# A change to a kernel

A Trainium2 kernel in raw Bass. Each change is traced through the code before it is run; then its result is given, and at the end why.

## The inputs

From the reference program:

~~~python
D_MODEL = 1024
BATCH = 1
SEQ = 512
DEPTH = 2
MEM_LEN = 256
DA_HEADS = 8
DA_HEAD_DIM = 64
DA_V_DIM = 2 * DA_HEAD_DIM
DA_WIDTH = DA_HEADS * DA_V_DIM
QK_WIDTH = DA_HEADS * 2 * DA_HEAD_DIM
LAMBDA_INIT_SCALE = 0.1
CONV_WIDTH = 512
CONV_K = 3
MEM_HEADS = 4
MEM_HEAD_DIM = 128
MEM_WIDTH = MEM_HEADS * MEM_HEAD_DIM
N_BRANCH = 3
ROPE_THETA = 10000.0
Q_BLOCK = 128
N_EXPERTS = 16
N_GROUPS = 4
EXPERTS_PER_GROUP = N_EXPERTS // N_GROUPS
TOP_K = 2
D_FF_EXPERT = 512
EXPERT_BLOCK = 128
LN_EPS = 1e-5
RMS_EPS = 1e-5
DEEPNORM_ALPHA = (2 * DEPTH) ** 0.25
DEEPNORM_BETA = (8 * DEPTH) ** -0.25
IN_SIZES = (QK_WIDTH, QK_WIDTH, DA_WIDTH, CONV_WIDTH, CONV_WIDTH, CONV_WIDTH, MEM_WIDTH, N_BRANCH * D_MODEL)
IN_COLS = sum(IN_SIZES)
IN_SPLITS = tuple(sum(IN_SIZES[:i + 1]) for i in range(len(IN_SIZES) - 1))
DEPTH_2 = 1
RWKV_WIDTH = D_MODEL // 2
RWKV_HEAD = 64
RWKV_HEADS = RWKV_WIDTH // RWKV_HEAD
DECAY_RANK = 64
AAA_RANK = 64
GATE_RANK = 128
LNX_EPS = 64e-5
def setup_inputs(seed=0):
    out = dict(first_inputs(seed))
    for name, value in second_inputs(seed + 1).items():
        if name != "x":
            out[name + "_2"] = value
    return out
def setup_inputs(seed=0):
    import zlib
    import numpy as np
    out = dict(_drawn_inputs(seed))
    spreads = {}
    factors = {'lambda_q1': 5.809,
     'lambda_q2': 4.24,
     'lambda_k2': 4.194,
     'diff_subln_g': 8.0,
     'router_bias': 6.678,
     'b_gate_2': 8.0,
     'rwkv_w2_2': 8.0,
     'rwkv_lnx_b_2': 4.518,
     's5_a_re_2': 200.0,
     's5_b_glu_2': 8.0,
     'ffn_conv_b_2': 3.472,
     's5_a_im_2': 34.576,
     's5_b_re_2': 47.888,
     's5_b_im_2': 47.624,
     's5_c_re_2': 47.864,
     's5_c_im_2': 48.096,
     's5_log_step_2': 37.2}
    for name, (base, spread) in spreads.items():
        noise = np.random.default_rng([zlib.crc32(name.encode()), seed]).standard_normal(out[name].shape)
        drawn = base * np.exp(spread * noise) if base else spread * noise
        out[name] = __import__('jax').numpy.asarray(drawn.astype(out[name].dtype))
    for name, factor in factors.items():
        out[name] = (out[name] * factor).astype(out[name].dtype)
    return out
~~~

## The kernel

This version passes the check below. Parts that the changes do not touch are left out, as marked.

~~~python
from contextlib import ExitStack, nullcontext
import math
import numpy as np
import concourse.bass as bass
from concourse import mybir
F32 = mybir.dt.float32
I32 = mybir.dt.int32
ALU = mybir.AluOpType
ACT = mybir.ActivationFunctionType
AX = mybir.AxisListType.X
P = 128
SEQ = 512
D = 1024
KT = D // P
TT = SEQ // P
# ... lines 16 to 19 left out
CONV = 512
CT = CONV // P
E_N = 16
# ... lines 23 to 30 left out
D_FF = 2816
FF_T = D_FF // P
# ... lines 33 to 39 stand in the diff
    same = chunk[:, None] == chunk[None, :]
    half = i % 64
    at, col = half[:, None], half[None, 0:64]
    near = at // 32 == col // 32
    tables = {
        "ident": np.eye(P),
        "ones": np.ones((P, P)),
        "ones_over_d": np.full((P, P), 1.0 / D),
        "head_ones": (i[:, None] // 64 == i[None, :] // 64),
# ... lines 49 to 56 stand in the diff
    rows = np.stack([np.broadcast_to(t % 32 != 0, (P, SEQ)), np.broadcast_to(t, (P, SEQ))], 1)
    inv_freq = (10000.0 ** (-np.arange(0, 64, 2) / 64)).astype(np.float32)
# ... lines 59 to 72 left out
        self.at, n = {}, 0
# ... lines 74 to 156 left out
def place_stream(names):
    slot, earlier, filled, kept = [], [], [], {}
    last, total, turn = [None] * (RING + 3), [0] * (RING + 3), 0
# ... lines 160 to 175 left out
        last[turn] = i
# ... lines 177 to 183 left out
        self.uses, self.of, self.turn = [0] * 8, {}, 0
    def plan(self, key, bank=None):
        if bank is None:
            bank, self.turn = self.turn, (self.turn + 1) % 8
        self.of[key] = (bank, self.uses[bank])
        self.uses[bank] += 1
    def bank(self, key):
        return self.ps[self.of[key][0]]
    def vacant(self, key):
        b, n = self.of[key]
        return self.free[b], n
    def full_sem(self, key):
        return self.full[self.of[key][0]]
    def made(self, key):
        b, n = self.of[key]
        return self.full[b], n + 1
    def free_sem(self, key):
        return self.free[self.of[key][0]]
    def read_done(self, key):
        b, n = self.of[key]
        return self.free[b], n + 1
class Tally:
    def __init__(self, sem):
        self.sem, self.base, self.made = sem, 0, 0
    def up(self):
        self.made += 1
        return self.sem
    def at(self, n):
        return self.sem, self.base + n
    def last(self):
        return self.sem, self.made
class Machine:
# ... lines 216 to 220 left out
        self.par = sb("par", [P, PARAMS.total])
# ... lines 222 to 253 left out
        self.slot_at, self.earlier, self.filled = place_stream(self.stream)
# ... lines 255 to 261 left out
    def c(self, name):
        return self.const[:, CONST_NAMES.index(name), :]
    def p(self, name, i=None):
        a, b = PARAMS.at[name]
        return self.par[:, a:b] if i is None else self.par[:, a + i:a + i + 1]
# ... lines 267 to 269 left out
    def tally(self, name):
        if name not in self.tallies:
            self.tallies[name] = Tally(self.sem(name))
        return self.tallies[name]
# ... lines 274 to 281 left out
        b, use = self.banks.of[key]
        self.last_uses[self.index[name]] = (self.banks.full[b], use + 1)
    def issue_weights(self, block):
        @block.sync
        def _(sp):
            static = {n: i for i, n in enumerate(static_names())}
            while self.issued < len(self.stream):
# ... lines 289 to 317 left out
                slot, full = self.ring[self.slot_at[i]], self.ring_full[self.slot_at[i]]
# ... lines 319 to 358 left out
        step = m.tally("dve_step")
# ... lines 360 to 371 left out
        act.activation(self.half, self.ang, ACT.Sin, scale=0.5).then_inc(m.tally("half_sine").up(), 1)
    def cosines(self, dve):
        m = self.m
        step = m.tally("dve_step")
# ... lines 376 to 393 left out
        m, exps, step = self.m, self.m.v[:, 50:54], self.m.tally("dve_step")
# ... lines 395 to 414 left out
def project(m, pe, key, w, col, kts=KT, rhs=None):
    rhs = rhs or (lambda k: m.XT[:, k, :])
    pe.wait_ge(*m.banks.vacant(key))
    bank = m.banks.bank(key)
    for k in range(kts):
        ins = pe.matmul(bank[:, :], w(k, col), rhs(k), start=k == 0, stop=k == kts - 1)
    ins.then_inc(m.banks.full_sem(key), 1)
def hold_clock(m, pe, bank, n):
    for _ in range(n):
        pe.matmul(bank[:, 0:P], m.c("ident"), m.c("ident"), start=True, stop=True)
# ... lines 425 to 440 left out
class SevenProducts:
    def __init__(self, m, x, token_sums):
        self.m, self.bk, self.x, self.T = m, m.banks, x, token_sums
# ... lines 444 to 447 left out
        for at, kind in enumerate("xzw"):
# ... lines 449 to 462 left out
        made, x, T = self.m.tally("token_sums"), lambda k, n: quarter(self.x, k, n), self.T
# ... lines 464 to 478 left out
        m, made, w, s = self.m, self.m.tally("weight_sums"), lambda p, k: self.w(n, p, k), lambda q: self.s(n, q)
# ... lines 480 to 492 left out
    def multiply(self, pe, n, tokens_left=False, pause=None, gap=lambda at: None):
        m, bk, T, x = self.m, self.bk, self.T, lambda k, h: quarter(self.x, k, h)
        name = self.names[n]
        weights, tokens = m.tally("weight_sums"), m.tally("token_sums")
        def product(kind, w, t, i, start):
            out, part = self.out(kind, n, i), slice(i * P, (i + 1) * P)
            for k in range(4):
                left, right = (t[:, k, part], w[:, k, :]) if tokens_left else (w[:, k, part], t[:, k, :])
                ins = pe.matmul(out, left, right, start=start and k == 0, stop=k == 3, skip_group_check=not start)
            return ins
        def first():
# ... lines 504 to 594 left out
        m, bk = self.m, self.bk
# ... lines 596 to 632 left out
    bk = m.banks
# ... lines 634 to 707 left out
        self.m, self.l, self.bk = m, l, m.banks
        self.keys = m.B[5][:, 4:6, :].rearrange("p a (b t) -> p (a b) t", b=2)
        self.values = [m.B[5][:, 6 + j, :] for j in range(2)]
    def plan(self):
        for j in range(6):
            self.bk.plan(("mk", self.l, j), self.BANK)
# ... lines 714 to 716 left out
        m, l, bk = self.m, self.l, self.bk
        j, first = (i // 4, 2 * (i % 4)) if i < 16 else (4 + (i - 16) // 8, (i - 16) % 8)
# ... lines 719 to 723 left out
        bank, slot = bk.bank(("mk", l, j)), m.slot_of(name)[:, :].rearrange("p (k n) -> p k n", k=8)
# ... lines 725 to 738 left out
        key = ("mk", self.l, j)
        act.wait_ge(*self.bk.made(key))
        bank = self.bk.bank(key)
        dest, made = (self.keys[:, j, :], bank[:, 0:MEM]) if j < 4 else (self.values[j - 4], bank[:, :])
        act.activation(dest, made, ACT.Copy).then_inc(self.bk.free_sem(key), 1)
def softmax_attention(m, l, kind, n_heads, comps, keys_of, score, values, out, scale, buf, mask, clear=False, beside=None):
    bk = m.banks
# ... lines 746 to 748 left out
    key = lambda what, *i: (kind + what, l, *i)
# ... lines 750 to 819 left out
        def finish(act, h):
            act.wait_ge(*bk.made(key("pv", h)))
            bank = bk.bank(key("pv", h))
            act.activation(out[:, h, :], bank[:, :], ACT.Copy).then_inc(bk.free_sem(key("pv", h)), 1)
# ... lines 824 to 908 left out
        rows = slice(64 * c, 64 * c + 64)
# ... lines 910 to 915 left out
    bk = m.banks
# ... lines 917 to 1029 left out
        self.col = [V[:, 16 * i:16 * i + 16] for i in range(15)]
# ... lines 1031 to 1042 left out
        step = m.tally("dve_step")
# ... lines 1044 to 1065 left out
        act.activation(sh, t2, ACT.Sin, scale=0.5).then_inc(m.tally("s5_prepared").up(), 1)
# ... lines 1067 to 1070 left out
        step = m.tally("dve_step")
# ... lines 1072 to 1117 left out
        step = m.tally("dve_step")
# ... lines 1119 to 1159 left out
    bk = m.banks
# ... lines 1161 to 1285 left out
    bk = m.banks
    R = m.B[5]
    at = [0]
# ... lines 1289 to 1298 left out
    first, second, both, rank = area(TT, E_N), area(TT, E_N), area(TT, E_N), area(TT, E_N)
# ... lines 1300 to 1305 left out
    in_front, one = area(TT, E_N), area(E_N)
# ... lines 1307 to 1598 left out
class CombineAndNorm:
    def __init__(self, m, l):
        self.m, self.l, self.bk = m, l, m.banks
        rows = lambda b: b[:, :, :].rearrange("p (t a) b -> p t (a b)", t=TT)
# ... lines 1603 to 1607 left out
    def plan(self):
        for q in range(TT):
            for h in range(2):
                self.bk.plan(("last", self.l, q, h), 2 * q + h)
        for j in range(KT):
            self.bk.plan(("fT", self.l, j), j)
# ... lines 1614 to 1619 left out
    def combine(self, dve):
        m, l, bk, step = self.m, self.l, self.bk, self.m.tally("dve_step")
        def gathered(q):
            rows, other = self.g[0][:, q, :], self.g[1][:, q, :]
# ... lines 1624 to 1632 left out
                dve.scalar_tensor_tensor(half, bk.bank(("last", l, q, h))[:, :], 1.0, half, ALU.mult, ALU.add,
                                         accum_out=self.total[:, q, h:h + 1]).then_inc(bk.free_sem(("last", l, q, h)), 1)
# ... lines 1635 to 1657 left out
        m, bk = self.m, self.bk
# ... lines 1659 to 1662 left out
        l, bk = self.l, self.bk
# ... lines 1664 to 1671 left out
    def spreads(self, act):
        m, step = self.m, self.m.tally("act_step")
# ... lines 1674 to 1679 left out
        for j in self.act_tiles:
            act.wait_ge(*self.bk.made(("fT", self.l, j)))
            act.activation(m.XT[:, j, :], self.bk.bank(("fT", self.l, j))[:, :], ACT.Identity, bias=self.shift[:, j:j + 1],
                           scale=self.gain[:, j:j + 1]).then_inc(self.bk.free_sem(("fT", self.l, j)), 1)
    def turn(self, pe):
        m, l, bk = self.m, self.l, self.bk
# ... lines 1686 to 1696 left out
def experts(m, l):
    bk = m.banks
# ... lines 1699 to 1711 left out
    with m.stage() as block:
# ... lines 1713 to 1724 left out
        def _(pe):
# ... lines 1726 to 1758 left out
            def gate_and_up(q):
# ... lines 1760 to 1762 left out
                for what, kind in (("g", "gate"), ("u", "up")):
                    pe.wait_ge(*m.landed((kind, l, n)))
                    slot = m.slot_of((kind, l, n))[:, :].rearrange("p (k f) -> p k f", k=8)
# ... lines 1766 to 1775 left out
            def down(q):
                n = order[q]
                pe.wait_ge(*m.landed(("down", l, n)))
                slot = m.slot_of(("down", l, n))[:, :].rearrange("p (k c) -> p k c", k=4)
# ... lines 1780 to 1896 left out
    def at(self, n):
        return self.sems[n % 2], self.base[n % 2] + 16 * (n // 2 + 1)
# ... lines 1899 to 1909 left out
        bk, key = self.m.banks, ("ms", self.tag)
# ... lines 1911 to 1913 left out
        act.activation(self.rstd, self.root, ACT.Exp, scale=-0.5).then_inc(self.ready.up(), 1)
    def multiply(self, pe, spare, ahead, middle, behind):
        m, bk, key = self.m, self.m.banks, ("ms", self.tag)
# ... lines 1917 to 1992 left out
def mixer(m):
    bk = m.banks
# ... lines 1995 to 2000 left out
    kk, bonus = m.B[5][:, 0:4, :], m.B[5][:, 4:8, :]
# ... lines 2002 to 2008 left out
    tok = lambda t: slice(t * P, (t + 1) * P)
    rows = lambda par: slice(64 * par, 64 * par + 64)
    hcol = lambda par, ct: slice(ct * P + 64 * par, ct * P + 64 * par + 64)
    heads = [(par, ct) for ct in range(4) for par in range(2)]
    fold = lambda t: t.rearrange("p (c t) -> p c t", t=P)
    A, Bh, Kh, Rh = kk, a, k, r
    pair = lambda b, i: b[:, i:i + 2, :].rearrange("p a (c t) -> p a c t", t=P)
    tokB, tokK, tokV = [m.B[0][:, 0, :], m.tmp[:, 3, :]], [m.B[0][:, 1, :], m.rt[:, :]], [m.B[0][:, 2, :], m.XT[:, 2, :]]
    by_head = lambda t: t.rearrange("p (h i) -> p h i", i=64)
    fresh = m.B[0][:, 4:6, :].rearrange("p k (h i) -> p k h i", i=64)
    power = [(fresh[:, 0], fresh[:, 1]), (by_head(m.B[0][:, 6, :]), by_head(m.B[0][:, 7, :]))]
    MkT, TTr = by_head(m.XT[:, 0, :]), by_head(m.XT[:, 1, :])
    W1, U = pair(m.XT, 4), pair(m.XT, 6)
# ... lines 2022 to 2024 left out
    yt, ysq = m.rotary[:, 0, :], m.rotary[:, 1, :]
    state = lambda n: m.state[:, (n + 7) % 8]
# ... lines 2027 to 2038 left out
    glu = m.B[4][:, 0:4, :]
    n_s = 16
    with m.stage() as block:
# ... lines 2042 to 2055 left out
        def plan(*key):
            bk.plan(key, RW_BANKS[turn[0] % len(RW_BANKS)])
            turn[0] += 1
        for j in range(CT):
            plan("bo", j)
        for tg in range(TT + 1):
            if tg < TT:
                for name in "ABK":
                    plan("tok", tg, name)
                for par in range(2):
                    plan("L", tg, par)
            for rnd in range(5):
                if tg < TT:
                    if rnd < 4:
# ... lines 2070 to 2079 stand in the diff
                if tg < TT and rnd == 2:
                    plan("tok", tg, "V")
# ... lines 2082 to 2085 left out
            if tg == TT:
                plan("glu", 3)
            if tg < TT:
                for par in range(2):
                    plan("u", tg, par)
# ... lines 2091 to 2098 stand in the diff
                plan("gb", tg - 1)
        for s in range(n_s):
# ... lines 2101 to 2107 left out
        def _(pe):
            def s5():
                for s in range(n_s + 2):
                    if s < n_s:
# ... lines 2112 to 2120 left out
                        for p in range(2):
                            pe.wait_ge(*bk.vacant(("bu", s, p)))
# ... lines 2123 to 2128 stand in the diff
                            pe.wait_ge(*bk.vacant(("sy", (s - 2) // 4)))
                        for i in range(2):
                            for o in (s - 3, s - 2):
                                part = slice(32 * (o % 4), 32 * (o % 4) + 32)
# ... lines 2133 to 2137 left out
            def feed():
                next(track, None)
# ... lines 2140 to 2176 left out
            for n in range(4):
                seven.multiply(pe, n, gap=lambda at: gap(n, at))
                if n == 0:
                    name = ("in2", 0, 4)
                    pe.wait_ge(*m.landed(name))
                    for j in (16, 17):
# ... lines 2183 to 2188 stand in the diff
                bank = bk.bank(("bo", j))
                pe.matmul(bank[:, :], m.c("head_ones"), bonus[:, j, :], start=True, stop=True).then_inc(bk.full_sem(("bo", j)), 1)
            pe.wait_ge(*bk.vacant(("sy", 0)))
            unread = bk.bank(("sy", 0))
            def gram(name, tg):
                left, right = grams[name]
# ... lines 2195 to 2222 left out
            def square_round(tg, rnd):
                if rnd == 0:
                    pe.wait_ge(*bk.vacant(("sq", tg, 0)))
                    hold_clock(m, pe, bk.bank(("sq", tg, 0)), 7)
                    pe.wait_ge(*bk.read_done(("L", tg, 0)))
                    pe.wait_ge(*bk.read_done(("L", tg, 1)))
# ... lines 2229 to 2232 left out
                M, MT = power[rnd % 2]
                if rnd < 4:
# ... lines 2235 to 2258 stand in the diff
                bank = bk.bank(("y", tg))
                pe.wait_ge(*bk.read_done(("rt", tg)))
                for ct in range(4):
                    for par in range(2):
                        out = bank[rows(par), ct * P:(ct + 1) * P]
# ... lines 2264 to 2271 left out
            def gate_products():
                pe.wait_ge(*m.landed(("glu", 0, 0)))
                pe.wait_ge(*m.tally("s5_gelu").at(4))
                for j in range(CT):
                    pe.wait_ge(*bk.vacant(("glu", j)))
                    for kt in range(CT):
                        ins = pe.matmul(bk.bank(("glu", j))[:, :], glu_w[:, kt, j * P:(j + 1) * P], u[:, kt, :], start=kt == 0, stop=kt == CT - 1)
                        if kt == CT - 1:
                            ins.then_inc(bk.full_sem(("glu", j)), 1)
                        yield
            gate_calls = gate_products()
            def fill(n):
                for _ in range(n):
# ... lines 2285 to 2292 stand in the diff
                if tg == TT - 1:
                    fill(2)
                else:
                    hold_clock(m, pe, bank, 5)
                pe.wait_ge(*m.tally("row_squares").at(tg + 1))
# ... lines 2298 to 2300 left out
                pe.wait_ge(*bk.vacant(("gb", tg)))
# ... lines 2302 to 2311 left out
                ins.then_inc(bk.full_sem(("gb", tg)), 1)
            def turned(tg, name, src):
                pe.wait_ge(*bk.vacant(("tok", tg, name)))
# ... lines 2315 to 2317 left out
                ins.then_inc(bk.full_sem(("tok", tg, name)), 1)
# ... lines 2319 to 2321 left out
            for tg in range(TT + 1):
                if tg < TT:
                    feed()
# ... lines 2325 to 2338 stand in the diff
                        if rnd == 0:
                            half_gram("MkT", tg)
# ... lines 2341 to 2346 left out
                        if rnd == 3:
                            for par in range(2):
                                pe.wait_ge(*bk.read_done(("MkT", tg, par)))
                            pe.wait_ge(*bk.read_done(("tok", tg, "V")))
# ... lines 2351 to 2362 left out
                if tg < TT:
                    pe.wait_ge(*bk.read_done(("mv", tg)))
                    pe.wait_ge(*bk.read_done(("tok", tg, "A")))
                    pe.wait_ge(*bk.read_done(("tt", tg, 4)))
# ... lines 2367 to 2380 left out
                    pe.wait_ge(*bk.vacant(("rt", tg)))
                    bank = bk.bank(("rt", tg))
# ... lines 2383 to 2394 stand in the diff
                                c = 2 * i + odd
                                t = slice(32 * c, 32 * c + 32)
                                at = odd * 256 + ct * 64
                                ins = pe.matmul(bk.bank(("G", tg, i))[rows(par), at:at + 64], U[t, par, ct, 64:128], tokB[tg % 2][t, hcol(par, ct)],
# ... lines 2399 to 2417 stand in the diff
            fill(4 * CT)
            m.last_use(("glu", 0, 0), ("glu", CT - 1))
# ... lines 2420 to 2427 left out
        def _(act):
            act.dma_start(m.dram["h_kept"], m.B[0][:, :, :]).then_inc(m.stored, 16)
            m.store_n += 16
            def keep_rates(at):
                for w, j in RATE_PAIRS[at]:
                    act.wait_ge(*bk.made(("rate", w, j)))
                    out, made = {"w": decay, "a": a, "g": g}[w][:, j, :], bk.bank(("rate", w, j))[:, :]
                    if w == "g":
                        act.activation(out, made, ACT.Copy).then_inc(bk.free_sem(("rate", w, j)), 1)
                    else:
                        act.activation(out, made, ACT.Sigmoid, bias=m.p({"w": "w0", "a": "a0"}[w], j)).then_inc(bk.free_sem(("rate", w, j)), 1)
            def keys(j):
                act.wait_ge(*m.tally("shifted_tile").at(SHIFTED.index(4 + j) + 1))
                act.activation(square[:, j, :], k[:, j, :], ACT.Square, scale=m.p("k_k", j)).then_inc(m.tally("key_squares").up(), 1)
                act.activation(kk[:, j, :], k[:, j, :], ACT.Identity, scale=m.p("k_k", j)).then_inc(m.tally("plain_keys").up(), 1)
            def exponentials(j):
# ... lines 2444 to 2446 left out
                act.activation(pinv[:, j, :], decay[:, j, :], ACT.Exp, scale=DECAY).then_inc(m.tally("inverse_decays").up(), 1)
                act.wait_ge(*m.tally("inverse_decays").at(j + 1))
                act.activation(decay[:, j, :], decay[:, j, :], ACT.Exp, scale=-DECAY).then_inc(m.tally("decays").up(), 1)
            for n in range(4):
# ... lines 2451 to 2472 left out
                if n == 0:
                    for j in (16, 17):
                        act.wait_ge(*bk.made(("p2", j)))
                        act.activation(u[:, j - 14, :], bk.bank(("p2", j))[:, :], ACT.Copy).then_inc(bk.free_sem(("p2", j)), 1)
# ... lines 2477 to 2479 left out
                    act.activation(gd, gd, ACT.Sigmoid).then_inc(m.tally("rank_values").up(), 1)
            act.wait_ge(m.stored, m.store_n)
# ... lines 2482 to 2487 stand in the diff
                if tg < TT:
                    if tg:
                        act.wait_ge(*bk.made(("u", tg - 1, 1)))
                    evict(("tok", tg, "A"), W1[:, :, :, 64:128], lambda b: b[:, :].rearrange("p (c a v) -> p a c v", a=2, v=64))
# ... lines 2492 to 2495 left out
                    for rnd in range(4):
                        M, MT = power[(rnd + 1) % 2]
                        if rnd == 1:
                            act.wait_ge(*m.tally("first_inverse").at(tg + 1))
                        evict(("sq", tg, rnd), M, lambda b: by_head(b[:, :]))
                        if rnd < 3:
                            evict(("sqT", tg, rnd), MT, lambda b: by_head(b[:, :]))
                        if rnd == 2:
# ... lines 2504 to 2525 stand in the diff
            for j in range(CT):
                act.wait_ge(*bk.made(("glu", j)))
                act.activation(glu[:, j, :], bk.bank(("glu", j))[:, :], ACT.Sigmoid, bias=m.p("b_glu", j)).then_inc(bk.free_sem(("glu", j)), 1)
# ... lines 2529 to 2566 left out
        def _(dve):
# ... lines 2568 to 2613 left out
            def feed(n=1):
                for _ in range(n):
                    if not whole[0]:
                        whole[0] = bool(next(track, True))
# ... lines 2618 to 2648 left out
            def decayed_key(j):
# ... lines 2650 to 2656 left out
                dve.tensor_copy(m.pc[:, :, j], p3[:, :, 31]).then_inc(m.tally("scaled_tiles").up(), 1)
            seven.sum_tokens(dve, (m.second_stored, 16))
            dve.wait_ge(m.second_loaded, 2 * 16)
            for n in range(4):
# ... lines 2661 to 2665 left out
                if n == 3:
# ... lines 2667 to 2671 left out
                    for j in range(CT):
                        dve.wait_ge(*m.tally("shifted_tile").at(SHIFTED.index(j) + 1))
                        dve.scalar_tensor_tensor(bonus[:, j, :], r[:, j, :], m.p("r_k", j), k[:, j, :], ALU.mult, ALU.mult).then_inc(m.tally("bonus_products").up(), 1)
# ... lines 2675 to 2687 left out
            dve.memset(state(0), 0.0).then_inc(m.tally("chunk_state").up(), 1)
            def values_and_bonuses():
                for c in range(4):
                    shift_tile(3, c)
                    yield
                for j in range(CT):
                    dve.wait_ge(*m.tally("shifted_tile").at(len(SHIFTED) - 3 + j))
# ... lines 2695 to 2701 stand in the diff
                dve.wait_ge(*bk.made((name, tg, par)))
                dve.tensor_tensor(dst[:, par], fold(bk.bank((name, tg, par))[:, :]), m.c(mask).unsqueeze(1).broadcast_to([P, 4, P]),
                                  ALU.mult).then_inc(bk.free_sem((name, tg, par)), 1)
            def masked(name, tg, dst, mask):
                for par in range(2):
                    masked_half(name, tg, dst, mask, par)
# ... lines 2708 to 2763 stand in the diff
                    if tg < TT and rnd > 0:
                        key = ("tt", tg, rnd)
                        dve.wait_ge(*bk.made(key))
                        dve.tensor_tensor(TTr, TTr, by_head(bk.bank(key)[:, :]), ALU.add).then_inc(bk.free_sem(key), 1)
                    if tg > 0 and rnd < 4:
                        next_state(tg - 1, rnd)
                    if tg < TT:
# ... lines 2771 to 2775 left out
                        if rnd == 0:
                            for par in range(2):
                                key = ("MkT", tg, par)
                                dve.wait_ge(*bk.made(key))
                                dve.tensor_tensor(MkT[:, 4 * par:4 * par + 4, :], bk.bank(key)[:, 0:256].rearrange("p (h i) -> p h i", i=64),
                                                  above.unsqueeze(1).broadcast_to([P, 4, 64]), ALU.mult).then_inc(bk.free_sem(key), 1)
                                feed()
                        if rnd == 1:
                            masked("NbT", tg, NbT[tg % 2], "chunk_upper_incl")
                        if rnd == 2:
                            masked("NkT", tg, NkT[tg % 2], "chunk_upper_incl")
# ... lines 2787 to 2798 stand in the diff
                    dve.tensor_tensor(Rt, fold(bk.bank(("rt", tg))[:, :]), Rh[:, :, tok(tg)], ALU.add).then_inc(bk.free_sem(("rt", tg)), 1)
                    feed()
                    for i in range(2):
                        dve.wait_ge(*bk.made(("G", tg, i)))
                        both = gt[:, 2 * i:2 * i + 2].rearrange("p s c k -> p (s c) k")
                        view = bk.bank(("G", tg, i))[:, :].rearrange("p (c k) -> p c k", k=64)
# ... lines 2805 to 2811 stand in the diff
                dve.tensor_tensor(glu[:, j, :], glu[:, j, :], u[:, j, :], ALU.mult)
        m.issue_weights(block)
def second_merge(m):
    bk = m.banks
# ... lines 2816 to 2822 left out
    with m.stage() as block:
# ... lines 2824 to 2838 left out
        def _(act):
            for n in range(4):
# ... lines 2841 to 2844 left out
                if n == 0:
                    for k in range(KT):
                        act.activation(squares[k], m.XT[:, k, :], ACT.Square).then_inc(m.tally("residual_squares").up(), 1)
# ... lines 2848 to 2880 left out
class TwoNorms:
    EARLY, LATE = range(4), range(4, 8)
    def __init__(self, m, rows, first, second):
        self.m, self.rows, self.first, self.second = m, rows, first, second
        self.residual_sum, self.square_sum, self.gained_sum, self.cross_sum = m.T
        self.root, self.r1, self.mean, self.r2 = (m.B[2][:, i, :] for i in range(4))
    def squares(self, act, tiles, kept, before=lambda k: None):
        m = self.m
        for k in tiles:
            before(k)
            act.activation(kept[:, k, :], self.rows[:, k, :], ACT.Square).then_inc(m.tally("row_squares2").up(), 1)
        for k in tiles:
            act.activation(m.B[5][:, k, :], self.rows[:, k, :], ACT.Square, scale=m.p(self.first, k)).then_inc(m.tally("gained_squares").up(), 1)
    def crosses(self, dve, tiles, before=lambda k: None):
# ... lines 2895 to 2900 left out
        m, step = self.m, self.m.tally("dve_step")
# ... lines 2902 to 2910 left out
def two_norms(m, rows, first, second):
    bk = m.banks
    norms = TwoNorms(m, rows, first, second)
    with m.stage() as block:
# ... lines 2915 to 2950 left out
        def _(dve):
# ... lines 2952 to 2960 left out
            def scale(k):
# ... lines 2962 to 3024 left out
def ffn_up(m):
    n_chunks, bk = FF_T // 2, m.banks
# ... lines 3027 to 3031 left out
    with m.stage() as block:
# ... lines 3033 to 3062 left out
        def _(dve):
            def convolve(j, i, p):
                col = 2 * j + i + FF_T * p
# ... lines 3066 to 3092 left out
class DownProducts(SevenProducts):
# ... lines 3094 to 3109 left out
        made, x, T = self.m.tally("token_sums"), lambda k, h: self.hidden(c, k, h), lambda q: self.sums_of_tokens(c, q)
# ... lines 3111 to 3116 left out
    def accumulate(self, pe, o, c):
        m, bk, n = self.m, self.bk, 3 * o + c
        weights, tokens, used = m.tally("weight_sums"), m.tally("token_sums"), m.tally("down_used")
        x, T = lambda k, h: self.hidden(c, k, h), lambda q: self.sums_of_tokens(c, q)
        def product(kind, w, t):
# ... lines 3122 to 3125 left out
            for i in range(2):
                out, part = bank[:, HALF * i:HALF * i + HALF], slice(i * P, (i + 1) * P)
                for k in range(steps):
                    ins = pe.matmul(out, w[:, k, part], t[:, k, :], start=c == 0 and i == 0 and k == 0, stop=c == 2 and i == 1 and k == steps - 1,
                                    skip_group_check=True)
# ... lines 3131 to 3158 left out
    def made(self, o, kind):
        return self.bk.bank(("fd", o, kind))[:, :].rearrange("p (i t) -> p i t", i=2)
# ... lines 3161 to 3171 left out
        bk, step = self.bk, self.m.tally("dve_step")
# ... lines 3173 to 3224 left out
    m.state = flat.rearrange("p (s c v) -> p s c v", s=8, v=64)
    m.lora = flat[:, 0:1024].rearrange("p (a b) -> p a b", a=2)
    m.reset = flat[:, 1280:1792]
    m.pc = m.v2[:, :].rearrange("p (g c) -> p g c", c=4)
    m.eye = m.wr[:, :, :].rearrange("p a b -> p (a b)")[:, 0:64]
# ... lines 3230 to 3250 left out
        m.slot = m.sb("slot", [P, 2, TT], I32)
# ... lines 3252 to 3277 left out
    par = np.zeros((P, PARAMS.total), np.float32)
# ... lines 3279 to 3305 left out
        elif kind in ("br_conv", "br_mem"):
# ... lines 3307 to 3346 left out
    const, rows, small = constants()
    tiles = lambda a: np.ascontiguousarray(a.T.reshape(KT, P, -1).transpose(1, 0, 2))
    s5_b, s5_c = _s5_matrices(i)
    wd = i["w_exp_down"].reshape(DEPTH, E_N, 4, P, D).transpose(0, 1, 3, 2, 4).reshape(DEPTH, E_N, P, 4096)
    up = lambda w: w.reshape(DEPTH, E_N, 8, P, FF_E).transpose(0, 1, 3, 2, 4).reshape(DEPTH, E_N, P, 4096)
# ... lines 3352 to 3382 left out
~~~

## The check

Each version is built for the chip and then run in the instruction-level simulator with its race detector on. The run must end, and the outputs must be finite and agree with the reference within bounds. A version can fail by a data race, a semaphore race, a deadlock, NaN or inf, wrong values, a read of memory that it has not written, or a refusal by the build. The simulator fills memory that was never written with NaN and refuses most reads of bytes that still belong to an earlier tile.

## Change 1, to the kernel above

~~~diff
--- before.py
+++ after.py
@@ -33,7 +33,7 @@
 MAGIC = 12582912.0
 TWO_PI_1, TWO_PI_2, TWO_PI_3 = 6.28125, 0.0019340515136718750, 1.2556659146e-06
 CONST_NAMES = ["ident", "ones", "ones_over_d", "head_ones", "causal", "earlier",
-               "below_above", "above_eye", "chunk_upper_incl"]
+               "below_above", "chunk_upper_incl", "centring"]
 def constants():
     i = np.arange(P)
     chunk = i // 32
@@ -49,8 +49,8 @@
         "causal": np.where(i[None, :] <= i[:, None], 0.0, -1e30),
         "earlier": (i[:, None] < i[None, :]),
         "below_above": np.concatenate([near & (at > col), near & (at < col)], 1),
-        "above_eye": np.concatenate([near & (at < col), at == col], 1),
         "chunk_upper_incl": same & (i[:, None] <= i[None, :]),
+        "centring": np.eye(P) - (i[:, None] // 64 == i[None, :] // 64) / 64.0,
     }
     c = np.stack([tables[n] for n in CONST_NAMES], 1).astype(np.float32)
     t = np.arange(SEQ)
@@ -2070,10 +2070,10 @@
                         plan("sq", tg, rnd)
                     if rnd < 3:
                         plan("sqT", tg, rnd)
-                    if rnd > 0:
-                        plan("tt", tg, rnd)
                 if tg > 0 and rnd < 4:
                     plan("s", tg - 1, rnd)
+                if tg < TT and rnd > 0:
+                    plan("tt", tg, rnd)
                 if tg < TT and rnd < 3:
                     for par in range(2):
                         plan(("MkT", "NbT", "NkT")[rnd], tg, par)
@@ -2091,8 +2091,6 @@
                 plan("rt", tg)
                 for i in range(2):
                     plan("G", tg, i)
-                for i in range(2):
-                    plan("H", tg, i)
             if tg > 0:
                 plan("gm", tg - 1)
                 plan("gv", tg - 1)
@@ -2123,6 +2121,7 @@
                             bank = bk.bank(("bu", s, p))
                             pe.matmul(bank[:, :], bmat[parts_of[p], p, s // 4, :], (moved[s // 4 % 2] if p else u[:, s // 4, :])[parts_of[p], :],
                                       start=True, stop=True).then_inc(bk.full_sem(("bu", s, p)), 1)
+                    yield
                     if s >= 3 and s % 2 == 1:
                         pe.wait_ge(*m.tally("s5_sums").at(s - 1))
                         if s % 4 == 3:
@@ -2183,6 +2182,7 @@
                         project(m, pe, ("p2", j), by512(m.slot_of(name)), j % 4, KT, h)
                     m.last_use(name, ("p2", 17))
             feed()
+            feed()
             for j in range(CT):
                 pe.wait_ge(*m.tally("bonus_products").at(j + 1))
                 pe.wait_ge(*bk.vacant(("bo", j)))
@@ -2235,24 +2235,40 @@
                     blockwise(("sq", tg, rnd), MT, M)
                 if rnd < 3:
                     blockwise(("sqT", tg, rnd), M, MT)
+                if tg:
+                    gains(tg - 1, rnd)
                 if rnd > 0:
                     if rnd == 1:
                         pe.wait_ge(*m.tally("first_inverse").at(tg + 1))
                     else:
                         pe.wait_ge(*bk.read_done(("tt", tg, rnd - 1)))
                     blockwise(("tt", tg, rnd), M, TTr)
-            def chain(tg, c):
+            def gains(tg, c):
+                if c == 4:
+                    return
                 pe.wait_ge(*bk.vacant(("s", tg, c)))
                 bank = bk.bank(("s", tg, c))
+                t = slice(32 * c, 32 * c + 32)
+                for ct in range(4):
+                    for par in range(2):
+                        pe.matmul(bank[rows(par), ct * 64:ct * 64 + 64], tokB[tg % 2][t, hcol(par, ct)], U[t, par, ct, 0:64], start=True, stop=False)
+                    for par in range(2):
+                        ins = pe.matmul(bank[rows(par), ct * 64:ct * 64 + 64], tokK[tg % 2][t, hcol(par, ct)], tokV[tg % 2][t, hcol(par, ct)],
+                                        start=False, stop=False)
+                ins.then_inc(m.tally("gains").up(), 1)
+            def chain(tg, c):
+                bank = bk.bank(("s", tg, c))
                 if tg == TT - 1:
-                    hold_clock(m, pe, bank, 3 if c else 10)
+                    pe.wait_ge(*bk.vacant(("glu", 0)))
+                    hold_clock(m, pe, bk.bank(("glu", 0)), 3 if c else 10)
+                pe.wait_ge(*m.tally("gains").at(4 * tg + c + 1))
                 pe.wait_ge(*m.tally("chunk_state").at(4 * tg + c + 1))
                 if c == 0:
                     pe.wait_ge(*bk.read_done(("G", tg, 0)))
                     pe.wait_ge(*bk.read_done(("G", tg, 1)))
                 for par, ct in heads:
                     ins = pe.matmul(bank[rows(par), ct * 64:ct * 64 + 64], gt[rows(par), c, ct, :], state(4 * tg + c)[rows(par), ct, :],
-                                    start=True, stop=True)
+                                    start=False, stop=True)
                 ins.then_inc(bk.full_sem(("s", tg, c)), 1)
             def outputs(tg):
                 pe.wait_ge(*bk.vacant(("y", tg)))
@@ -2285,8 +2301,8 @@
                     next(gate_calls, None)
             def centre(tg):
                 pe.wait_ge(*bk.vacant(("gm", tg)))
-                pe.wait_ge(*m.tally("mixed_rows").at(tg + 1))
-                pe.matmul(bk.bank(("gm", tg))[:, :], m.c("head_ones"), yt, start=True, stop=True).then_inc(bk.full_sem(("gm", tg)), 1)
+                pe.wait_ge(*bk.read_done(("y", tg)))
+                pe.matmul(bk.bank(("gm", tg))[:, :], m.c("centring"), yt, start=True, stop=True).then_inc(bk.full_sem(("gm", tg)), 1)
             def spread_rstd(tg):
                 pe.wait_ge(*bk.vacant(("gv", tg)))
                 bank = bk.bank(("gv", tg))
@@ -2325,14 +2341,20 @@
                     for name, src in zip("ABK", (A, Bh, Kh)):
                         turned(tg, name, src)
                     half_gram("L", tg)
+                    feed()
                 for rnd in range(5):
-                    if tg < TT and (rnd == 3 or rnd == 1 and tg):
+                    slot = tg < TT and (rnd == 3 or rnd == 1 and tg)
+                    if slot:
                         feed()
                     if tg < TT:
                         square_round(tg, rnd)
+                    if tg == TT and rnd < 4:
+                        gains(tg - 1, rnd)
                     if tg > 0 and rnd < 4:
                         chain(tg - 1, rnd)
-                    if (tg, rnd) == (TT, 1):
+                    if slot:
+                        feed()
+                    if (tg, rnd) == (TT, 3):
                         for _ in track:
                             pass
                     if tg < TT:
@@ -2383,12 +2405,11 @@
                     for par, ct in heads:
                         ins = pe.matmul(bank[rows(par), ct * P:(ct + 1) * P], U[:, par, ct, 64:128], NbT[tg % 2][:, par, ct, :], start=True, stop=True)
                     ins.then_inc(bk.full_sem(("rt", tg)), 1)
+                    feed()
                     pe.wait_ge(*bk.read_done(("tok", tg, "B")))
                     pe.wait_ge(*bk.read_done(("tok", tg, "K")))
                     for i in range(2):
                         pe.wait_ge(*bk.vacant(("G", tg, i)))
-                    for i in range(2):
-                        pe.wait_ge(*bk.vacant(("H", tg, i)))
                     for odd in range(2):
                         for par, ct in heads:
                             for i in range(2):
@@ -2399,19 +2420,6 @@
                                                 start=True, stop=True)
                                 if odd and (par, ct) == (1, 3):
                                     ins.then_inc(bk.full_sem(("G", tg, i)), 1)
-                        for ct in range(4):
-                            for left, right in ((tokB, lambda t, par: U[t, par, ct, 0:64]), (tokK, lambda t, par: tokV[tg % 2][t, hcol(par, ct)])):
-                                for par in range(2):
-                                    for i in range(2):
-                                        c = 2 * i + odd
-                                        t = slice(32 * c, 32 * c + 32)
-                                        at = odd * 256 + ct * 64
-                                        ins = pe.matmul(bk.bank(("H", tg, i))[rows(par), at:at + 64], left[tg % 2][t, hcol(par, ct)], right(t, par),
-                                                        start=left is tokB, stop=left is tokK)
-                                        if (par, ct) == (1, 3) and left is tokK:
-                                            ins.then_inc(bk.full_sem(("H", tg, i)) if odd else m.tally("half_gains").up(), 1)
-                        if not odd:
-                            pe.wait_ge(*m.tally("half_gains").last())
                 if tg > 0:
                     centre(tg - 1)
                     spread_rstd(tg - 1)
@@ -2482,6 +2490,10 @@
             def evict(key, out, view=lambda b: b):
                 act.wait_ge(*bk.made(key))
                 act.activation(out, view(bk.bank(key)), ACT.Copy).then_inc(bk.free_sem(key), 1)
+            def copy_outputs(tg):
+                if tg:
+                    act.wait_ge(*m.tally("normed_rows").at(tg))
+                evict(("y", tg), yt, lambda b: b[:, :])
             for j in range(CT):
                 evict(("bo", j), bonus[:, j, :], lambda b: b[:, :])
             for tg in range(TT + 1):
@@ -2504,22 +2516,27 @@
                             evict(("tok", tg, "V"), tokV[tg % 2], lambda b: b[:, :])
                     evict(("mv", tg), W1[:, :, :, 0:64], lambda b: b[:, :].rearrange("p (a c v) -> p a c v", a=2, v=64))
                     if tg:
-                        act.wait_ge(*bk.made(("y", tg - 1)))
+                        copy_outputs(tg - 1)
                     for par in range(2):
                         evict(("u", tg, par), U[:, par], lambda b: fold(b[:, :]))
                     if tg == TT - 1:
                         act.dma_start(m.B[0][:, :, :], m.dram["h_kept"]).then_inc(m.restored, 16)
-                    for i in range(2):
-                        first = (4 * tg + 2 * i) % 8
-                        evict(("H", tg, i), m.state[:, first:first + 2], lambda b: b[:, :].rearrange("p (s c v) -> p s c v", s=2, v=64))
+                if tg == 0:
+                    for j in range(CT):
+                        act.wait_ge(*m.tally("bonuses").at(j + 1))
+                        act.activation(g[:, j, :], g[:, j, :], ACT.Identity, scale=m.p("lnx_w", j)).then_inc(m.tally("weighted_gates").up(), 1)
                 if tg == TT:
+                    copy_outputs(tg - 1)
                     for c in range(4):
                         act.wait_ge(*bk.read_done(("sy", c)))
                         act.activation(u[:, c, :], u[:, c, :], ACT.Gelu_apprx_tanh).then_inc(m.tally("s5_gelu").up(), 1)
                     act.activation(m.v[:, 63:64], m.small[:, ROW_EPS], ACT.Sqrt)
                 if tg > 0:
-                    act.wait_ge(*m.tally("centred_rows").at(tg))
-                    act.activation(ysq, yt, ACT.Square).then_inc(m.tally("row_squares").up(), 1)
+                    act.wait_ge(*bk.made(("gm", tg - 1)))
+                    if tg > 1:
+                        act.wait_ge(*m.tally("finished_rows").at(tg - 1))
+                    act.activation(ysq, bk.bank(("gm", tg - 1))[:, :], ACT.Square).then_inc(m.tally("row_squares").up(), 1)
+                    act.activation(yt, bk.bank(("gm", tg - 1))[:, :], ACT.Copy).then_inc(bk.free_sem(("gm", tg - 1)), 1)
                     act.wait_ge(*m.tally("row_variances").at(tg))
                     act.activation(rstd, rstd, ACT.Sqrt).then_inc(m.tally("row_roots").up(), 1)
             act.dma_start(m.XT[:, :, :], m.dram["x_kept"]).then_inc(m.restored, 16)
@@ -2695,7 +2712,7 @@
                     dve.wait_ge(*bk.read_done(("bo", j)))
                     dve.tensor_tensor(bonus[:, j, :], bonus[:, j, :], v[:, j, :], ALU.mult).then_inc(step.up(), 1)
                     dve.wait_ge(*step.last())
-                    dve.tensor_scalar(bonus[:, j, :], bonus[:, j, :], m.p("lnx_b", j), None, ALU.add).then_inc(m.tally("bonuses").up(), 1)
+                    dve.scalar_tensor_tensor(bonus[:, j, :], bonus[:, j, :], m.p("lnx_b", j), g[:, j, :], ALU.add, ALU.mult).then_inc(m.tally("bonuses").up(), 1)
                     yield
             values = values_and_bonuses()
             def masked_half(name, tg, dst, mask, par):
@@ -2708,56 +2725,52 @@
                     feed()
             def next_state(tg, c):
                 new = state(4 * tg + c + 1)
-                dve.wait_ge(*bk.read_done(("H", tg, c // 2)))
+                if c == 0 and tg:
+                    dve.wait_ge(*bk.made(("y", tg - 1)))
                 dve.wait_ge(*bk.made(("s", tg, c)))
-                dve.tensor_tensor(new, bk.bank(("s", tg, c))[:, 0:256].rearrange("p (c v) -> p c v", v=64), new, ALU.add).then_inc(bk.free_sem(("s", tg, c)), 1)
-                dve.wait_ge(*bk.read_done(("s", tg, c)))
-                dve.tensor_tensor(new, new, m.pc[:, 4 * tg + c, :].unsqueeze(2).broadcast_to([P, 4, 64]), ALU.mult).then_inc(m.tally("chunk_state").up(), 1)
-            def finish(tg):
-                rows4 = lambda t: t[:, :, tok(tg)]
-                y3 = fold(yt)
-                dve.wait_ge(*bk.made(("gm", tg)))
-                dve.scalar_tensor_tensor(yt, bk.bank(("gm", tg))[:, :], -1.0 / 64, yt, ALU.mult, ALU.add).then_inc(m.tally("centred_rows").up(), 1)
-                dve.wait_ge(*m.tally("centred_rows").at(tg + 1))
-                dve.memset(m.v[:, 62:63], 0.0).then_inc(bk.free_sem(("gm", tg)), 1)
-                feed()
+                dve.tensor_tensor(new, bk.bank(("s", tg, c))[:, 0:256].rearrange("p (c v) -> p c v", v=64),
+                                  m.pc[:, 4 * tg + c, :].unsqueeze(2).broadcast_to([P, 4, 64]), ALU.mult).then_inc(m.tally("chunk_state").up(), 1)
+                dve.wait_ge(*m.tally("chunk_state").at(4 * tg + c + 2))
+                dve.memset(m.v[:, 62:63], 0.0).then_inc(bk.free_sem(("s", tg, c)), 1)
+            def row_scales(tg):
                 dve.wait_ge(*bk.made(("gv", tg)))
                 dve.tensor_scalar(rstd, bk.bank(("gv", tg))[:, 0:8], 1.0 / 64, 64e-5, ALU.mult, ALU.add).then_inc(m.tally("row_variances").up(), 1)
                 dve.wait_ge(*m.tally("row_roots").at(tg + 1))
                 dve.memset(m.v[:, 62:63], 0.0).then_inc(bk.free_sem(("gv", tg)), 1)
                 dve.reciprocal(rstd, rstd).then_inc(m.tally("row_rstd").up(), 1)
                 feed()
+            def finish(tg):
+                rows4 = lambda t: t[:, :, tok(tg)]
                 dve.wait_ge(*bk.made(("gb", tg)))
-                dve.tensor_tensor(yt, yt, bk.bank(("gb", tg))[:, :], ALU.mult).then_inc(bk.free_sem(("gb", tg)), 1)
-                dve.wait_ge(*bk.read_done(("gb", tg)))
-                feed()
-                dve.tensor_tensor(y3, y3, m.p("lnx_w").unsqueeze(2).broadcast_to([P, 4, P]), ALU.mult).then_inc(step.up(), 1)
+                dve.wait_ge(*bk.read_done(("gm", tg)))
+                dve.tensor_tensor(ysq, yt, bk.bank(("gb", tg))[:, :], ALU.mult).then_inc(m.tally("normed_rows").up(), 1)
+                dve.wait_ge(*m.tally("normed_rows").at(tg + 1))
+                dve.memset(m.v[:, 62:63], 0.0).then_inc(bk.free_sem(("gb", tg)), 1)
+                if tg == 0:
+                    dve.wait_ge(*m.tally("weighted_gates").at(CT))
+                dve.tensor_tensor(fold(ysq), fold(ysq), rows4(g), ALU.mult).then_inc(step.up(), 1)
                 dve.wait_ge(*step.last())
-                feed()
-                dve.tensor_tensor(y3, y3, rows4(bonus), ALU.add).then_inc(step.up(), 1)
-                dve.wait_ge(*step.last())
-                feed()
-                dve.tensor_tensor(rows4(r), y3, rows4(g), ALU.mult).then_inc(step.up(), 1)
-                dve.wait_ge(*step.last())
+                dve.tensor_tensor(rows4(r), fold(ysq), rows4(bonus), ALU.add).then_inc(m.tally("finished_rows").up(), 1)
             below_above = m.c("below_above").rearrange("p (k i) -> p k i", i=64)
-            above, eye64 = m.c("above_eye")[:, 0:64], m.c("above_eye")[:, 64:P]
+            above = m.c("below_above")[:, 64:P]
+            def first_matrices(tg):
+                for par in range(2):
+                    key = ("L", tg, par)
+                    dve.wait_ge(*bk.made(key))
+                    dve.tensor_tensor(fresh[:, :, 4 * par:4 * par + 4, :], bk.bank(key)[:, :].rearrange("p (k h i) -> p k h i", k=2, i=64),
+                                      below_above.unsqueeze(2).broadcast_to([P, 2, 4, 64]), ALU.mult).then_inc(bk.free_sem(key), 1)
+                dve.wait_ge(*bk.read_done(("L", tg, 0)))
+                dve.wait_ge(*bk.read_done(("L", tg, 1)))
+                if tg:
+                    dve.wait_ge(*bk.made(("u", tg - 1, 1)))
+                dve.tensor_tensor(TTr, fresh[:, 1], m.eye.unsqueeze(1).broadcast_to([P, 8, 64]), ALU.add).then_inc(m.tally("first_inverse").up(), 1)
+            first_matrices(0)
             for tg in range(TT + 1):
-                if tg < TT:
-                    for par in range(2):
-                        key = ("L", tg, par)
-                        dve.wait_ge(*bk.made(key))
-                        dve.tensor_tensor(fresh[:, :, 4 * par:4 * par + 4, :], bk.bank(key)[:, :].rearrange("p (k h i) -> p k h i", k=2, i=64),
-                                          below_above.unsqueeze(2).broadcast_to([P, 2, 4, 64]), ALU.mult).then_inc(bk.free_sem(key), 1)
-                    dve.wait_ge(*bk.read_done(("L", tg, 0)))
-                    dve.wait_ge(*bk.read_done(("L", tg, 1)))
-                    if tg:
-                        dve.wait_ge(*bk.made(("u", tg - 1, 1)))
-                    dve.tensor_tensor(TTr, fresh[:, 1], eye64.unsqueeze(1).broadcast_to([P, 8, 64]), ALU.add).then_inc(m.tally("first_inverse").up(), 1)
-                    if tg == 0:
-                        for _ in range(4):
-                            next(values)
-                    else:
-                        feed(6)
+                if tg == 0:
+                    for _ in range(4):
+                        next(values)
+                elif tg < TT:
+                    feed(6)
                 for rnd in range(5):
                     if tg < TT and (rnd == 3 or rnd == 1 and tg):
                         flush()
@@ -2787,12 +2800,6 @@
                 if tg == TT:
                     for _ in track:
                         pass
-                if tg > 0:
-                    dve.wait_ge(*bk.made(("y", tg - 1)))
-                    dve.tensor_copy(yt, bk.bank(("y", tg - 1))[:, :]).then_inc(m.tally("mixed_rows").up(), 1)
-                    dve.wait_ge(*m.tally("mixed_rows").at(tg))
-                    dve.memset(m.v[:, 62:63], 0.0).then_inc(bk.free_sem(("y", tg - 1)), 1)
-                    feed()
                 if tg < TT:
                     flush()
                     dve.wait_ge(*bk.made(("rt", tg)))
@@ -2805,7 +2812,10 @@
                         dve.tensor_tensor(both, view, m.eye.unsqueeze(1).broadcast_to([P, 8, 64]), ALU.add).then_inc(bk.free_sem(("G", tg, i)), 1)
                         feed()
                 if tg > 0:
+                    row_scales(tg - 1)
                     finish(tg - 1)
+                if tg < TT - 1:
+                    first_matrices(tg + 1)
                 flush()
             for j in range(CT):
                 dve.wait_ge(*bk.read_done(("glu", j)))
~~~

### Trace

1. Hunks in order.
- CONST_NAMES drops `above_eye` and adds `centring`. The table count stays nine.
- Bank plan: "tt" moves after "s", and "H" is gone.
- S5 track gains a `yield`, with extra `feed()` calls to match.
- PE: new `gains(tg, c)` writes the "s" bank. `chain` then writes the same bank with `start=False`, and its `hold_clock` moves to bank ("glu", 0).
- `centre` multiplies by `centring` after `read_done(("y", tg))`.
- The "H" products and the `half_gains` tally leave PE.
- ACT: `copy_outputs` evicts "y" to `yt`. The "H" eviction goes, `g` is scaled by `lnx_w`, and `ysq` and `yt` are made from "gm".
- DVE: bonus becomes (bonus + lnx_b)*g. `next_state` reads only the "s" bank. `finish` is split, and `first_matrices` moves to the end of the previous trip.

2. Constants: does any removed name have a reader left? `above` now is `m.c("below_above")[:, 64:P]`, whose second half is `near & (at < col)`, the same values as before. `eye64` is replaced by `m.eye`, which the G eviction already broadcasts as `m.eye.unsqueeze(1).broadcast_to([P, 8, 64])`. `centring` is symmetric, so its use as the stationary operand gives y minus the head mean. These close.

3. Plan order against use order. For tg=1, rnd=1 the plan gives sq, sqT, s(0,1), tt(1,1). PE issues sq, sqT, `gains(0, 1)` on bank s(0,1), tt(1,1), then `chain(0, 1)`. DVE takes tt and then `next_state(0, 1)`. Vacancy waits therefore follow planned order. At tg=TT, `gains(tg - 1, rnd)` is called directly, and `if c == 4: return` covers rnd=4. No cycle shows here.

4. Now the accumulation in the "s" bank, by hand for tg=0, c=0. `rows(0)` is partitions 0-63 (quadrants 0 and 1), and `rows(1)` is 64-127 (quadrants 2 and 3).
- ct=0: for par 0 and 1, `pe.matmul(bank[rows(par), ct * 64:ct * 64 + 64], tokB..., U[...], start=True, stop=False)` writes columns 0-63 and sets their bits. The tokK product with `start=False` adds there. Columns 0-63 hold the whole gain, bits set.
- ct=1: the tokB product again has `start=True`, on columns 64-127. The Trainium skill's PSUM page states that a first matmul clears written-bits over the whole 2 KiB bank in every quadrant it writes, and keeps the data. For par=0 that clears quadrants 0 and 1, columns 0-63 included; for par=1 likewise quadrants 2 and 3. Data stays, bits of columns 0-63 are now clear. Columns 64-127 get set, and tokK adds to them.
- ct=2 clears the bits of columns 64-127, and sets 128-191.
- ct=3 clears those of 128-191, and sets 192-255.
After `ins.then_inc(m.tally("gains").up(), 1)`, all four column groups hold correct gains, yet only columns 192-255 have bits set.

5. Does `chain` add to them? Its matmul is `bank[rows(par), ct * 64:ct * 64 + 64], gt[...], state(...)` with `start=False, stop=True`. Under the same rule, a matmul without the first flag adds where the bit is set and overwrites where it is clear. For ct=3 it adds. For ct=0, 1 and 2 it overwrites, so the gain disappears from 192 of 256 columns in both partition halves. For tg=0, c=0, `dve.memset(state(0), 0.0)` makes the product zero: those columns become 0 instead of the B and K gain.

6. Could something restore the lost gain? `next_state` now multiplies only the "s" bank by `m.pc`. The old add of an H-filled `new` is removed, along with the ACT eviction of "H". Nothing else carries the gain. Was the removed form exposed in the same way? The old H loop finished tokB and tokK for one ct before the next ct's start, and no later matmul added to that bank, so cleared bits did no harm. The new form puts a third product after all the starts, which is the difference.

7. Does a builder check meet this first? Elsewhere the code passes `skip_group_check` where a group continues after its stop or without its own start. The new matmuls pass no such argument, and a second start occurs in a bank with an open group. How the builder treats an open group under a second start is not printed, so no refusal can be claimed. By the PSUM page the chip raises no error; only the numbers differ.

8. `hold_clock` on ("glu", 0): its matmul is start and stop over columns 0-127. It waits for vacancy, and `gate_products` starts its own group with `start=kt == 0`. The printed `fill(2)` calls for tg=TT-1 come in `spread_rstd`, after the four chains. Whether another fill sits inside those rounds is in left-out lines.

9. `yt` and `ysq`. ACT writes `yt` from "y". PE waits `read_done(("y", tg))` and reads it. ACT then waits `made(("gm", tg - 1))` before overwriting `yt`, so PE's read is over. DVE waits `read_done(("gm", tg))` before reading `yt`. The next `copy_outputs` waits `normed_rows.at(tg)`. `ysq` is rewritten only after `finished_rows.at(tg - 1)`, and DVE overwrites it after "gb" is made, behind PE's variance product. Each access has its wait.

10. State ring of eight: `next_state(tg, 0)` waits `made(("y", tg - 1))`. The slots of n and n-8 coincide, so states 4tg+1 to 4tg+4 replace 4tg-7 to 4tg-4, read by the outputs of trips at or before tg-1. PE finishes matmuls in order, so that wait covers them.

11. `first_matrices(tg + 1)` at the end of trip tg waits on L(tg+1), made by PE in its next trip. PE's trip tg needs `row_variances` and `row_rstd`, which DVE delivers in `row_scales` just before. `dve.wait_ge(*bk.made(("u", tg - 1, 1)))` guards `TTr`. No cycle is visible. The `g` scaling waits `bonuses.at(j + 1)`, incremented by the very op that reads `g`, so it is ordered; the drains of `values` are partly unseen.

12. Weighing: the certain fault is the repeated `start=True` per ct in `gains`, which clears the bits that `chain` relies on. On every schedule three quarters of each chunk's state lose their B and K gains. Values stay finite, because the overwritten data is a product of a finite state. From the second chunk on the state is wrong, so the mixer output should differ far beyond bounds. A group-check refusal is the lesser possibility. The forecast is wrong values.

Verdict before the run: it gives wrong values (chance of passing: 6 in 100).

### Result

The version failed with a data race.

~~~text
PsumBankConflict: PSUM bank conflict (core 0): PE WRITE(bank1) and the earlier PE WRITE(bank1) both use PSUM bank 1, partitions 0-31, and nothing orders them: the earlier instruction is PE instruction #5323 and engine PE is only synchronized with PE instructions through #5296. PSUM collision: two Tensor Engine matmuls from different row tiles (stationary operands at SBUF partitions 0 and 32, tiling mode 32x64) write the same PSUM bank quadrant (partitions 0-63 and 0-63) without ordering. The PE array runs different row tiles of one tiling mode concurrently; on trn2 this is NRT error 1004 (PSUM_COLLISION) at 4 or more fp32 columns per matmul and silently wrong sums at 1-2 columns.
Prior Instruction I-18721 :  PE Matmult out=[dt.float32@bank1_set+192:[[512, 64], [1, 64]]] in=[dt.float32@B0_set+384:[[4096, 32], [1, 64]], dt.float32@XT_set+3520:[[4096, 32], [1, 64]]] start_tensor_calc=True stop_tensor_calc=True tile_size=(32, 64) tile_position=(0, 0) 
Current Instruction I-18725 :  PE Matmult out=[dt.float32@bank1_set+256:[[512, 64], [1, 64]]] in=[dt.float32@B0_set+131072:[[4096, 32], [1, 64]], dt.float32@XT_set+134208:[[4096, 32], [1, 64]]] start_tensor_calc=True stop_tensor_calc=True tile_size=(32, 64) tile_position=(32, 0) 
~~~

## Trying a fix

The message sets I-18721 (bank1_set+192, B0_set+384, tile_position (0, 0)) against I-18725 (bank1_set+256, B0_set+131072, tile_position (32, 0)). With `at = odd * 256 + ct * 64`, these are the "G" products for `i` = 0: `odd` = 0, `ct` = 3, then `odd` = 1, `ct` = 0. Their `c` is 0, then 1, so row tiles 0 and 32 write one bank quadrant. Removing "H" also removed its `half_gains` wait, which ordered these halves. "G" needs its own increments and wait between halves, which leaves "H" out. The three-product "s" bank has the fault of steps 4 and 5: its start belongs on `ct` = 0 only. The later columns then carry `skip_group_check`, as `SevenProducts` does without a start. `gains` to `chain` already has its wait.

~~~diff
--- before.py
+++ after.py
@@ -2252,8 +2252,9 @@
                 for ct in range(4):
                     for par in range(2):
-                        pe.matmul(bank[rows(par), ct * 64:ct * 64 + 64], tokB[tg % 2][t, hcol(par, ct)], U[t, par, ct, 0:64], start=True, stop=False)
+                        pe.matmul(bank[rows(par), ct * 64:ct * 64 + 64], tokB[tg % 2][t, hcol(par, ct)], U[t, par, ct, 0:64], start=ct == 0, stop=False,
+                                  skip_group_check=ct > 0)
                     for par in range(2):
                         ins = pe.matmul(bank[rows(par), ct * 64:ct * 64 + 64], tokK[tg % 2][t, hcol(par, ct)], tokV[tg % 2][t, hcol(par, ct)],
-                                        start=False, stop=False)
+                                        start=False, stop=False, skip_group_check=ct > 0)
                 ins.then_inc(m.tally("gains").up(), 1)
             def chain(tg, c):
@@ -2269,5 +2270,5 @@
                 for par, ct in heads:
                     ins = pe.matmul(bank[rows(par), ct * 64:ct * 64 + 64], gt[rows(par), c, ct, :], state(4 * tg + c)[rows(par), ct, :],
-                                    start=False, stop=True)
+                                    start=False, stop=True, skip_group_check=ct > 0)
                 ins.then_inc(bk.full_sem(("s", tg, c)), 1)
             def outputs(tg):
@@ -2419,6 +2420,8 @@
                                 ins = pe.matmul(bk.bank(("G", tg, i))[rows(par), at:at + 64], U[t, par, ct, 64:128], tokB[tg % 2][t, hcol(par, ct)],
                                                 start=True, stop=True)
-                                if odd and (par, ct) == (1, 3):
-                                    ins.then_inc(bk.full_sem(("G", tg, i)), 1)
+                                if (par, ct) == (1, 3):
+                                    ins.then_inc(bk.full_sem(("G", tg, i)) if odd else m.tally("half_gains").up(), 1)
+                        if not odd:
+                            pe.wait_ge(*m.tally("half_gains").last())
                 if tg > 0:
                     centre(tg - 1)
~~~

Both "G" banks finish the even row tile before the odd one begins. In the "s" bank only `ct` = 0 clears the written-bits of each partition half, so later columns overwrite stale data, then accumulate, and `chain` adds to every gain. The tally costs one semaphore beyond the failing version. Remaining risks are the group bookkeeping for `ct` = 0 and the ("glu", 0) vacancy and fills, which rest on left-out lines. A pass is more likely than not. Chance of passing: 70 in 100.

The patched version deadlocked.

~~~text
DeadlockException: Deadlock detected!
simulate(): machine quiescent with 46 timeline(s) still parked — deadlock:
  core 0 I-18746: parked on DeviceAcquire { device: Engine { engine: PE, component: WAIT_STAGE }, role: OTHER, parts: DeviceParts { mask: 65535, mode: 0 } }
  core 0 I-18746: parked on SemWait { wait: SyncWait { sync_type: semaphore, id: 113, ant_name: Some("bank_free5"), wait_mode: sem_ge_imm, wait_value: Some(148), wait_reg: None }, receive_overhead_ns: 29 }
  core 0 I-18748: parked on DeviceAcquire { device: Engine { engine: PE, component: WAIT_STAGE }, role: OTHER, parts: DeviceParts { mask: 65535, mode: 0 } }
  core 0 I-18749: parked on DeviceAcquire { device: Engine { engine: PE, component: WAIT_STAGE }, role: OTHER, parts: DeviceParts { mask: 65535, mode: 0 } }
[cut]
~~~

### A second try, on top of the first

The run ends in a deadlock and prints no bank conflict; the first try's "G" fault no longer shows, though the values are still untested. I-18746 of PE is parked until bank_free5 reaches 148; the list is cut. Its number lies just past the "G" products, so likely it is the S5 `feed()` opening trip 1, waiting on a "bu" vacancy. PE issues that `feed()` before `half_gram("L", tg)`. DVE ends trip 0 with `first_matrices(tg + 1)`, which waits for ("L", 1, 0), and only then calls `flush()`, likely the call that finishes the S5 step freeing that bank. Each waits for the other. Before the change that `flush()` preceded the "L" wait. The repair swaps the two calls and keeps `first_matrices` in the earlier trip. Trace step 11 missed this edge.

~~~diff
--- before.py
+++ after.py
@@ -2818,7 +2818,7 @@
                     row_scales(tg - 1)
                     finish(tg - 1)
+                flush()
                 if tg < TT - 1:
                     first_matrices(tg + 1)
-                flush()
             for j in range(CT):
                 dve.wait_ge(*bk.read_done(("glu", j)))
~~~

With `flush()` first, DVE frees the S5 bank before it waits on "L", as in the version before the change, and PE can pass its opening `feed()` and make "L". The same order then serves trips 1 and 2. Left open are the ("glu", 0) vacancy taken by `chain`, the group bookkeeping of the "s" bank, which this run may not have reached, and the left-out S5 code. The odds favour a pass modestly. Chance of passing: 66 in 100.

The patched version passed the check.

The run confirms that the patched version, not run on a chip, ends with values within bounds. The half-way wait in "G" and the single start in "s" cure real faults, though the start was never tested alone. That `flush()` frees the parked bank is a guess at left-out lines, but swapping the calls ended the deadlock. Given up: `first_matrices` no longer precedes the `flush()` that closes a trip. `skip_group_check` leaves the group check off for `ct > 0`.

## Why change 1 failed

The rule that decides the first case comes from the message and from the Trainium skill's PSUM page: different row tiles may not write one bank and quadrant at once. Before the change, the last "H" products of the first half raised `half_gains`, and PE's wait on it also held back the second half of "G". The matmuls write 64 columns, and the page measured error 1004 from 4 fp32 columns per matmul upward, so a chip meets this fault too.

The second fault is, as far as the cut list and the printed lines show, a cycle of waits. An engine must not wait for a product ahead of work of its own that the producer needs first. The order `flush()`, then the wait on "L", had protected these lines.

The trace in hindsight. Step 1 noted that "The "H" products and the `half_gains` tally leave PE", but no later step asked what that wait ordered. Step 6 looked at the removed block only as a carrier of the gain. The code that stays keeps `for odd in range(2)` and `c = 2 * i + odd` with the same "G" bank for both values of `odd`. The same slip therefore holds for `i` = 1, with row tiles 64 and 96.

Steps 4 and 5 describe another fault, which the PSUM page supports: repeated starts clear bits before `chain` adds. No run showed it by itself. Step 12 put it first wrongly, because `gains` first runs in trip 1, after "G" of trip 0.

Step 11 found no cycle because it followed only `row_variances`, `row_rstd` and `u`. It left out the S5 track, whose `feed()` on PE comes before "L" and whose `flush()` on DVE had come to stand after the wait for "L".

To carry over. When a change removes a block of matmuls together with a semaphore wait, check whether matmuls that stay write one PSUM bank and quadrant from different row tiles on the two sides of that wait. When it moves a wait earlier, check that no work now behind that wait is needed by the engine that must satisfy it.
